# A change to a kernel

A Trainium2 kernel in raw Bass. Each change is traced through the code before it is run; then its result is given, and at the end why.

## The inputs

From the reference program:

~~~python
D_MODEL = 1024
BATCH = 1
SEQ = 256
DEPTH = 2
D_MIX = D_MODEL
GROUP_W = D_MIX // 4
HEAD_DIM = 64
GLA_HEADS = GROUP_W // HEAD_DIM
GLA_GATE_RANK = 16
GLA_GATE_NORMALIZER = 16.0
GLA_CHUNK = 64
FOX_HEADS = GROUP_W // HEAD_DIM
FOX_BLOCK = 128
SSM_HEADS = GROUP_W // HEAD_DIM
SSM_HEAD_DIM = HEAD_DIM
SSM_GROUPS = 2
SSM_STATE = 128
SSM_CONV = 4
SSM_CHUNK = 128
SSM_XBC = GROUP_W + 2 * SSM_GROUPS * SSM_STATE
SC_GROUPS = 4
SC_CONV = 3
D_FF = 2816
EPS = 1e-6
GLA_COLS = 4 * GROUP_W + GLA_GATE_RANK
FOX_COLS = 3 * GROUP_W + FOX_HEADS
SSM_COLS = GROUP_W + SSM_XBC + SSM_HEADS
SC_COLS = 3 * GROUP_W
IN_COLS = GLA_COLS + FOX_COLS + SSM_COLS + SC_COLS
NSA_HEADS = 8
NSA_KV_HEADS = 2
NSA_GROUP = NSA_HEADS // NSA_KV_HEADS
MOBA_HEADS = 8
MIX_WIDTH = (NSA_HEADS + MOBA_HEADS) * HEAD_DIM
ROT_DIM = HEAD_DIM // 4
ROPE_THETA = 500000.0
CMP_LEN = 32
CMP_STRIDE = 16
CMP_HIDDEN = 256
SLC_BLOCK = 64
SLC_TOPN = 16
WINDOW = 512
MOBA_BLOCK = 256
MOBA_TOPK = 3
def setup_inputs(seed=0):
    out = dict(first_inputs(seed))
    for name, value in second_inputs(seed + 1).items():
        if name != "x":
            out[name + "_2"] = value
    return out
def setup_inputs(seed=0):
    import zlib
    import numpy as np
    out = dict(_drawn_inputs(seed))
    spreads = {}
    factors = {'ffn1_norm': 3.231,
     'gla_b_gate': 3.86,
     'gla_norm': 8.0,
     'fox_b_forget': 2.673,
     'fox_q_norm': 6.02,
     'fox_k_norm': 7.46,
     'fox_out_norm': 4.628,
     'ssm_conv_b': 3.214,
     'ssm_norm': 4.972,
     'sc_out_norm': 5.037,
     'ffn2_norm': 5.89,
     'norm_ffn1_2': 8.0,
     'norm_mix_2': 8.0,
     'pos_ck_2': 8.0,
     'pos_cv_2': 18.985,
     'norm_ffn2_2': 8.0,
     'norm_final_2': 7.847}
    for name, (base, spread) in spreads.items():
        noise = np.random.default_rng([zlib.crc32(name.encode()), seed]).standard_normal(out[name].shape)
        drawn = base * np.exp(spread * noise) if base else spread * noise
        out[name] = jnp.asarray(drawn.astype(out[name].dtype))
    for name, factor in factors.items():
        out[name] = (out[name] * factor).astype(out[name].dtype)
    return out
~~~

## The kernel

This version passes the check below. Parts that the changes do not touch are left out, as marked.

~~~python
from contextlib import ExitStack
import numpy as np
import concourse.bass as bass
from concourse import mybir
F32 = mybir.dt.float32
F32R = mybir.dt.float32r
I32 = mybir.dt.int32
ALU = mybir.AluOpType
ACT = mybir.ActivationFunctionType
AX = mybir.AxisListType.X
P = 128
SEQ, D, FF, DEPTH = 256, 1024, 2816, 2
NT = SEQ // P
KD = D // P
GW, HD, H = 256, 64, 4
EPS = 1e-6
# ... lines 17 to 19 left out
RING = 6
AHEAD = 4
STEPS = FF // P
FFN_SLOTS = 3 * STEPS
# ... lines 24 to 34 left out
MIX_W = 16640
SPARE = 8192
# ... lines 37 to 71 left out
    at, out = 0, {}
# ... lines 73 to 76 left out
CON, CON_W = columns([("ident", P), ("negq", P), ("negT", P), ("glam", P), ("greset", 2 * SEQ),
# ... lines 78 to 84 left out
    def add(self, name, bank, by_slot=None, times=1):
# ... lines 86 to 96 left out
    for T in range(NT):
        for half in range(2):
# ... lines 99 to 101 left out
    for T in range(NT):
        for half in range(2):
# ... lines 104 to 121 left out
        for name, bank in AFTER1.get(c, ()):
# ... lines 123 to 147 left out
        for at, name, bank in ((GATES_TURNED, "gatesT", 7), (HID0_TURNED, ("hidT", 0), 7), (KC_DONE, "kc", 4), (CMP_SCORED, "cmp_s", 4),
                               (CMP_TURNED, "cmp_pt", 2), (HID1_TURNED, ("hidT", 1), 0), (VC_DONE, "vc", 1),
                               (CMP_WEIGHED, ("cmp_o", 0), 2), (CMP_WEIGHED, ("cmp_o", 1), 3)):
# ... lines 151 to 157 left out
class Layer:
    def __init__(self, l, blk):
        self.l, self.blk = l, blk
        self.turns = TURNS2 if blk else TURNS1
        pos = positions(MIX2 if blk else MIX1)
        self.pos = pos + [pos[-1] + 1 + n for n in range(RING)]
        self.one = l + 1
        self.deep = l + blk * DEPTH
        self.each = self.deep + 1
        self.slot0 = l * (LAYER2 if blk else LAYER1) + blk * DEPTH * LAYER1
    def bank(self, name):
        b, k, _, _ = self.turns.of[name]
        return b, self.l * self.turns.count[b] + (self.blk * DEPTH * TURNS1.count[b] + k)
    def fulls(self, name):
        b, _, k, _ = self.turns.of[name]
        return self.l * self.turns.fulls[b] + (self.blk * DEPTH * TURNS1.fulls[b] + k)
    def raw_use(self, n):
        place = self.pos[n] % RING
        per = [sum(p % RING == place for p in positions(m)) for m in (MIX1, MIX2)]
        return place, self.l * per[self.blk] + (self.blk * DEPTH * per[0] + sum(p % RING == place for p in self.pos[:n]))
    def splits(self, n):
        return self.slot0 + n + 1 + RING
    def before(self, n):
        p = self.pos[n] - RING
        while p >= 0 and p not in self.pos:
            p -= RING
        return self.pos.index(p) if p >= 0 else p
def build(nc, x_d, w_d, gain_d, last_gain_d, par1_d, par2_d, con_d, out_d):
    with ExitStack() as ctx:
        def sb(name, shape, dt=F32):
            return ctx.enter_context(nc.sbuf_tensor(name, shape, dt))
        def sem(name):
            return ctx.enter_context(nc.semaphore(name))
        raw = sb("raw", [P, RING, SLOT])
        whi = sb("whi", [P, RING, SLOT], F32R)
        wlo = sb("wlo", [P, RING, SLOT], F32R)
        x = sb("x", [P, NT, D])
        xs = sb("xs", [P, NT, D])
        turned = sb("turned", [P, KD, 2, SEQ], F32R)
        thi, tlo = turned[:, :, 0, :], turned[:, :, 1, :]
        gain = sb("gain", [P, 3 * KD])
# ... lines 199 to 203 left out
        con = sb("con", [P, CON_W])
# ... lines 205 to 209 left out
        stat = sb("stat", [P, 256])
        mix = sb("mix", [P, MIX_W])
        kept = mix[:, 0:4 * SEQ].rearrange("p (s c n) -> p s c n", s=2, c=2)
        twin = [ctx.enter_context(nc.psum_tensor(f"twin{b}", [P, 1024], F32)) for b in range(4)]
        tiles = [twin[s][:].rearrange("p (c n) -> p c n", c=2) for s in range(2)]
        bank = [twin[b // 2][:, (b % 2) * 512:(b % 2 + 1) * 512] for b in range(8)]
        def c_(name):
            return con[:, CON[name][0]:CON[name][1]]
# ... lines 218 to 221 left out
        ident = c_("ident")
# ... lines 223 to 243 left out
            ("vsw", 512), ("mv", 1024), ("gate", 64), ("gex", SEQ), ("hidT", 512), ("hid", 128),
            ("hu", 128), ("hk", 64), ("hv", 128), ("hvr", 256), ("kc", 32), ("vcd", 512), ("cs", 256), ("cpT", 256),
            ("P", 1536), ("pt", 1536), ("nm", 8), ("rowsum", 8), ("fac", 8), ("R", 256), ("ywin", 1024),
            ("cmx", 16), ("csum", 16), ("cfac", 16)])
        def m1(name, width):
# ... lines 249 to 256 stand in the diff
        slot_used = sem("slot_used")
# ... lines 258 to 264 stand in the diff
        sg_done = sem("sg_done")
        hf_done = sem("hf_done")
        hhi_done = sem("hhi_done")
        act_own, dve_own = sem("act_own"), sem("dve_own")
        sm_max = sem("sm_max")
        events = {}
        def ev(name):
            if name not in events:
                events[name] = sem(name)
            return events[name]
        def wait_full(eng, L, name):
            b, _, _, by_slot = L.turns.of[name]
            if by_slot is None:
                eng.wait_ge(bank_full[b], L.fulls(name) + 1)
            else:
                eng.wait_ge(slot_used, L.slot0 + (by_slot + 1 + RING))
        def wait_drained(eng, L, name):
            b, k = L.bank(name)
            eng.wait_ge(bank_read[b], k + 2)
        def claim(pe, L, name):
            b, k = L.bank(name)
            pe.wait_ge(bank_read[b], k + 1)
            return bank[b]
        def updated(eng, L, w, T, half):
            if w == 0:
                b, k = L.bank(("R", 0) if (T, half) == (NT - 1, 1) else ("acc", 0, T, half))
                eng.wait_ge(bank_read[b], k + 1)
            else:
                wait_drained(eng, L, ("acc", 0, T, half) if w == 1 else ("wo", T, half))
        def ffn_slot(L, w):
            return AHEAD + (0, FFN_SLOTS, FFN_SLOTS + (MIX2 if L.blk else MIX1))[w]
        def turned_x(w, k):
            return turned[:, k] if w == 0 else early[k // 4][:, k % 4]
        def early_ready(eng, L, w, j):
            if w == 1:
                eng.wait_ge(ev("early_lower"), 4 * L.deep + j + 1)
            else:
                wait_drained(eng, L, ("norm", w, j))
        def gain_of(L, w, k):
            return gain[:, w * KD + k:w * KD + k + 1]
        def psum(L, name):
            return bank[L.bank(name)[0]]
        def full(L, name, ins):
            ins.then_inc(bank_full[L.bank(name)[0]], 1)
        def drained(L, name, ins):
            ins.then_inc(bank_read[L.bank(name)[0]], 1)
# ... lines 311 to 313 left out
            def step(self, ins):
                self.n += 1
                ins.then_inc(self.done, 1)
            def wait(self):
                self.eng.wait_ge(self.done, self.n)
            def link(self, ins):
                self.step(ins)
                self.wait()
        def roped_of(m):
            if m == KSW:
                return m2("kr", 512)
            if m in (Q0, Q1):
                c = (m == Q1) * 512
                return m2("qr", 1024)[:, c:c + 512]
            c = [M0, M1, M2, M3].index(m) * 512
# ... lines 329 to 334 stand in the diff
        @block.sync
        def _(sp):
            def snap(value):
                return value if isinstance(value, int) else sp.snap(value)
            def load(L, n, i=0):
                place, uses = L.raw_use(n)
                slot = snap(L.slot0 + n + RING * i)
                free = snap(L.splits(L.before(n)) + RING * i)
                sp.wait_ge(split_done, free)
                sp.dma_start(raw[:, place, :], w_d[bass.ds(slot, 1)].rearrange("a p n -> (a p) n")).then_inc(s_raw[place], 16)
# ... lines 345 to 353 stand in the diff
                src, width = (par2_d, PAR2_W) if blk else (par1_d, PAR1_W)
                sp.dma_start(par[:, 0:width], src[bass.ds(row, 1)].rearrange("a p n -> (a p) n")).then_inc(s_par, 16)
                for n in range(FFN_SLOTS, FFN_SLOTS + mixer):
                    load(L, n)
# ... lines 358 to 363 stand in the diff
                sp.wait_ge(bank_read[b], used)
# ... lines 365 to 383 stand in the diff
            for place in range(RING):
                sp.wait_ge(s_raw[place], 16 * last_uses(place))
        @block.gpsimd
        def _(pool):
            def split_lo(L, n, i=0):
                place, _ = L.raw_use(n)
                pool.wait_ge(hi_done, L.slot0 + (n + 1) + RING * i)
                nc.gpsimd.tensor_tensor(wlo[:, place, :], raw[:, place, :], whi[:, place, :].bitcast(F32), ALU.subtract).then_inc(split_done, 1)
            pool.sem_inc(split_done, RING)
            for L in layers:
                mixer = MIX2 if L.blk else MIX1
                with pool.Fori(0, FFN_SLOTS // RING) as i:
                    for n in range(RING):
                        split_lo(L, n, i)
                for n in range(FFN_SLOTS, FFN_SLOTS + mixer):
                    split_lo(L, n)
                with pool.Fori(0, FFN_SLOTS // RING) as i:
                    for n in range(RING):
                        split_lo(L, FFN_SLOTS + mixer + n, i)
        @block.tensor
        def _(pe):
            def wait_slot(L, n, i=0):
                pe.wait_ge(split_done, L.splits(n) + RING * i)
            def fm_part(L, n, out, ks, w, start, stop, ready=None, wide=False):
                r = L.pos[n] % RING
                for k in ks:
                    both = turned_x(w, k)
                    if ready is not None and k % 2 == 0:
                        ready(k // 2)
# ... lines 413 to 420 left out
            def fm_tile(L, n, out, i=0, w=0, ready=None, midway=None, wide=False):
                wait_slot(L, n, i)
                fm_part(L, n, out, range(KD // 2), w, True, False, ready, wide)
                if midway is not None:
                    midway()
                fm_part(L, n, out, range(KD // 2, KD), w, False, True, ready, wide).then_inc(slot_used, 1)
            def head(L, w, n, first, second, wide=False):
                ready = lambda j: early_ready(pe, L, w, j)
                low, high = range(KD // 2), range(KD // 2, KD)
                wait_slot(L, n)
                fm_part(L, n, first, low, w, True, False, ready, wide)
# ... lines 432 to 434 left out
                fm_part(L, n, first, high, w, False, True, ready, wide).then_inc(slot_used, 1)
                fm_part(L, n + 1, second, high, w, False, True, None, wide).then_inc(slot_used, 1)
            def root_spread(L, w, name):
                out = claim(pe, L, name)
                pe.wait_ge(ev("root_ready"), 3 * L.deep + w + 1)
                for T in range(NT):
                    mm = pe.matmul(out[:, T * P:(T + 1) * P], stat[:, T:T + 1].to_broadcast([P, P]), ident, start=(T == 0), stop=True,
                                   skip_group_check=True)
                full(L, name, mm)
            def tm_half(L, n, out, T):
# ... lines 445 to 447 left out
                for k in range(KD):
                    r, c = L.pos[n + k // 4] % RING, (k % 4) * GW
                    hi, lo = whi[:, r, c:c + GW], wlo[:, r, c:c + GW]
                    ahi, alo = thi[:, k, T * P:(T + 1) * P], tlo[:, k, T * P:(T + 1) * P]
                    o = out[:, T * GW:(T + 1) * GW]
                    pe.matmul(o, ahi, hi, start=(k == 0), stop=False)
                    pe.matmul(o, alo, hi, start=False, stop=False)
                    mm = pe.matmul(o, ahi, lo, start=False, stop=(k == KD - 1))
                    if T == NT - 1 and k % 4 == 3:
                        mm.then_inc(slot_used, 1)
# ... lines 458 to 460 left out
            def acc_part(L, n, ahi, alo, acc, half, T, first, last):
                r = L.pos[n] % RING
                o = (claim(pe, L, acc(T, half)) if first else psum(L, acc(T, half)))[:]
                hi, lo = whi[:, r, half * 512:(half + 1) * 512], wlo[:, r, half * 512:(half + 1) * 512]
                pe.matmul(o, ahi[:, T * P:(T + 1) * P], hi, start=first, stop=False)
                pe.matmul(o, alo[:, T * P:(T + 1) * P], hi, start=False, stop=False)
                mm = pe.matmul(o, ahi[:, T * P:(T + 1) * P], lo, start=False, stop=last)
                if last and (T, half) != (NT - 1, 1):
                    full(L, acc(T, half), mm)
                return mm
            def acc_slot(L, n, ahi, alo, acc, first=False, i=0):
                wait_slot(L, n, i)
                for half in range(2):
                    for T in range(NT):
                        mm = acc_part(L, n, ahi, alo, acc, half, T, first, False)
                mm.then_inc(slot_used, 1)
            def tail(L, slots, acc, next_norm):
                last = slots[-1][0]
                for half in range(2):
                    for n, ahi, alo, inputs_ready in slots:
                        if half == 0:
                            inputs_ready()
                            wait_slot(L, n)
                        for T in range(NT):
                            mm = acc_part(L, n, ahi, alo, acc, half, T, False, n == last)
                        if half == 1:
                            mm.then_inc(slot_used, 1)
                            if n == slots[0][0]:
# ... lines 489 to 504 stand in the diff
                for j, out in zip((2 * half, 2 * half + 1), outs):
                    for c in range(2):
                        for T in range(NT):
                            k = 2 * j + c
                            mm = pe.transpose(out[:, c * SEQ + T * P:c * SEQ + (T + 1) * P], x[:, T, k * P:(k + 1) * P], ident)
                    full(L, ("norm", w, j), mm)
            def ffn(L, f, next_norm):
                base = f * (FFN_SLOTS + (MIX2 if L.blk else MIX1))
                steps0 = (2 * L.deep + f) * STEPS
                accs = lambda T, half: ("acc", f, T, half)
                def gate_up(n, s, turn, i=0, midway=None, wide=True):
                    b, k = L.bank(("up", f, s))
                    pe.wait_ge(bank_read[b], k + turn + 1)
                    fm_tile(L, base + n, bank[2 * s], i, 2 * f, midway=midway, wide=wide)
                    fm_tile(L, base + n + 1, bank[2 * s + 1], i, 2 * f, wide=wide)
                def h_ready(step, i=0):
                    b, k = L.bank(("up", f, step % 2))
                    pe.wait_ge(bank_read[b], k + step // 2 + 2 + i)
                def down(n, step, i=0, first=False):
                    h_ready(step, i)
                    c = (step % 2) * SEQ
                    acc_slot(L, base + n, hhi[:, c:c + SEQ], hlo[:, c:c + SEQ], accs, first, i)
                head(L, 2 * f, base, bank[0], bank[1], wide=True)
                gate_up(2, 1, 0, midway=lambda: root_spread(L, 2 * f, ("R", f)))
                down(4, 0, first=True)
                with pe.Fori(0, STEPS // 2 - 2) as i:
# ... lines 531 to 536 left out
                slots = []
                for n, step, c in ((FFN_SLOTS - 3, STEPS - 3, SEQ), (FFN_SLOTS - 2, STEPS - 2, 0), (FFN_SLOTS - 1, STEPS - 1, 2 * SEQ)):
                    made = lambda step=step: h_ready(step)
                    slots.append((base + n, hhi[:, c:c + SEQ], hlo[:, c:c + SEQ], made))
                if next_norm is None:
                    last_tail(L, slots, accs)
                else:
                    tail(L, slots, accs, next_norm)
# ... lines 545 to 547 left out
            half_rows = lambda h: slice(HD * h, HD * h + HD)
            def turn_probs(L, p, probs):
                for h in range(2):
                    out = claim(pe, L, ("pt", p, h))
                    wait_drained(pe, L, ("s", p, h))
                    for c in range(3):
                        mm = pe.transpose(out[:, c * P:(c + 1) * P], probs[:, h * 384 + c * P:h * 384 + (c + 1) * P], ident)
# ... lines 555 to 561 left out
            def spread(out, factor, tiles):
                for t in range(tiles):
                    for T in range(NT):
                        for h in range(2):
                            c = t * SEQ + T * P
                            mm = pe.matmul(out[half_rows(h), c:c + P], factor(t, T, h).to_broadcast([P, HD]), ident,
                                           start=(t == 0 and T == 0), stop=True, skip_group_check=True)
                return mm
            def early_tile(L, c, n, out):
                if c in (2, 3):
                    fm_tile(L, n, out, w=1, midway=(lambda: root_spread(L, 1, ("R", "mix"))) if c == 2 else None)
                else:
                    fm_tile(L, n, out, ready=(lambda j: wait_drained(pe, L, ("norm", 1, j))) if c == 4 else None)
            def first_mixer(L):
# ... lines 576 to 585 left out
                def gate_logits():
                    out = claim(pe, L, "gla_z")
                    pe.wait_ge(s_par, 16 * L.deep + 16)
# ... lines 589 to 801 left out
            def second_mixer(L):
# ... lines 803 to 813 left out
                def compress(c, s, n, out):
# ... lines 815 to 825 left out
                    mm.then_inc(slot_used, 1)
# ... lines 827 to 831 left out
                def pair_scores(p):
# ... lines 833 to 837 left out
                    last = 3 + r if kind == "moba" else 1 + r // 2
                    out = [claim(pe, L, ("s", p, h)) for h in range(2)]
                    wait_drained(pe, L, ("rot", ROPED[last]))
# ... lines 841 to 886 left out
                def compressed_scores():
# ... lines 888 to 891 left out
                    pe.matmul(out[:, 0:256], ident, c_("cmpmask"), start=True, stop=False, skip_group_check=True)
# ... lines 893 to 898 left out
                def compressed_turned():
                    out = claim(pe, L, "cmp_pt")
                    pe.wait_ge(ev("cmp_probs"), L.one)
                    for T in range(NT):
                        mm = pe.transpose(out[:, T * P:(T + 1) * P], m2("cs", 256)[:, T * P:(T + 1) * P], ident)
# ... lines 904 to 924 left out
                for c in range(2, MIX2):
# ... lines 926 to 951 left out
                    if c == KC_DONE:
                        pe.wait_ge(s_par, 16 * L.deep + 16)
# ... lines 954 to 957 left out
                        compressed_turned()
                    if c == VC_DONE:
                        compressed_values()
                    if c == CMP_WEIGHED:
# ... lines 962 to 968 stand in the diff
                ffn(L, 0, (L, 1))
                (first_mixer, second_mixer)[L.blk](L)
                ffn(L, 1, (behind[at], 0) if at in behind else None)
        @block.scalar
        def _(act):
            def split_hi(L, n, i=0):
                place, uses = L.raw_use(n)
                act.wait_ge(s_raw[place], 16 * uses + 16 * i + 16)
                act.wait_ge(slot_used, L.slot0 + (L.before(n) + 1 + RING) + RING * i)
                nc.scalar.copy(whi[:, place, :], raw[:, place, :]).then_inc(hi_done, 1)
            def squares(L, w, half):
                for T in range(NT):
                    updated(act, L, w, T, half)
                    h = slice(half * 512, half * 512 + 512)
                    c = P + NT * half + T
                    nc.scalar.activation(xs[:, T, h], x[:, T, h], ACT.Square, scale=D ** -0.5,
                                     accum_out=stat[:, c:c + 1]).then_inc(sq_done, 1)
            def upper_x(L, w, half):
                for j in (2 * half, 2 * half + 1):
                    wait_full(act, L, ("norm", w, j))
                    for c in range(2):
                        k = 2 * j + c
                        nc.scalar.activation(turned_x(w, k)[:, 0, :], psum(L, ("norm", w, j))[:, c * SEQ:(c + 1) * SEQ], ACT.Copy,
                                             scale=gain_of(L, w, k)).then_inc(thi_done, 1)
            def root_kept(L, name):
                wait_full(act, L, name)
                drained(L, name, nc.scalar.copy(root[:], psum(L, name)[:, 0:SEQ]))
            def norm(L, w, soon):
# ... lines 997 to 1008 stand in the diff
                    act.wait_ge(ev("rescaled"), 4 * L.deep + j + 1)
                    nc.scalar.copy(thi[:, 2 * j:2 * j + 2, :], psum(L, ("norm", 1, j))[:].rearrange("p (k n) -> p k n", k=2)).then_inc(ev("upper_again"), 1)
                    if j < 3:
                        split_hi(L, FFN_SLOTS + AHEAD + 1 + j)
            def ffn(L, f, last=False):
                base = f * (FFN_SLOTS + (MIX2 if L.blk else MIX1))
                steps0 = (2 * L.deep + f) * STEPS
                def lower_kept(s, j, up, i=0):
                    act.wait_ge(slot_used, L.slot0 + (base + up + 1 + RING) + RING * i)
                    nc.scalar.copy(kept[:, s], tiles[s][:, :, SEQ:2 * SEQ]).then_inc(lower_done, 1)
                def step(s, j, between, behind, i=0, at=None):
                    c = s * SEQ if at is None else at
                    act.wait_ge(rooted_done, steps0 + (j + 1) + 2 * i)
                    nc.scalar.activation(kept[:, s, 0, :], tiles[s][:, 0, 0:SEQ], ACT.Silu).then_inc(sg_done, 1)
                    for n in between:
                        split_hi(L, base + n, i)
                    act.wait_ge(hf_done, steps0 + (j + 1) + 2 * i)
                    nc.scalar.copy(hhi[:, c:c + SEQ], tiles[s][:, 1, 0:SEQ]).then_inc(hhi_done, 1)
                    for n in behind:
                        split_hi(L, base + n, i)
# ... lines 1029 to 1033 left out
                with act.Fori(0, STEPS // 2 - 2) as i:
# ... lines 1035 to 1040 left out
                step(0, STEPS - 2, (n - 2,), (n - 1,) if last else (n - 1, n))
                step(1, STEPS - 1, (), () if last else (n + 1, n + 2), at=2 * SEQ)
            def first_mixer(L, own):
                xbcs = m1("xbcs", 6 * SEQ).rearrange("p (t n) -> p t n", t=6)
                def take(name, dst, src, func=ACT.Copy):
# ... lines 1046 to 1052 left out
                def with_squares(name, copy, square, done, source, scale=1.0):
                    wait_full(act, L, name)
                    nc.scalar.activation(square, source, ACT.Square).then_inc(done, 1)
                    drained(L, name, nc.scalar.activation(copy, source, ACT.Copy, scale=scale))
# ... lines 1057 to 1059 left out
                def pair_exps(t):
                    act.wait_ge(sm_max, L.l * 2 + (t + 1))
                    for e in range(2):
                        S, pr = psum(L, ("s", t, e)), m1("P", 1536)[:, (2 * t + e) * 384:(2 * t + e + 1) * 384]
                        for T, cols in ((0, slice(0, P)), (1, slice(P, 3 * P))):
                            f = T * 4 + t * 2 + e
                            ins = nc.scalar.activation(pr[:, cols], S[:, cols], ACT.Exp, bias=m1("nm", 8)[:, f:f + 1], accum_out=m1("rowsum", 8)[:, f:f + 1])
# ... lines 1067 to 1070 left out
                act.wait_ge(s_par, 16 * L.deep + 16)
                normalised(L)
                for c in range(MIX1):
# ... lines 1074 to 1112 left out
                    if c == 12:
# ... lines 1114 to 1116 left out
                        nc.scalar.activation(bank[7][:, 0:SEQ], m1("rows", 6 * SEQ)[:, 2 * SEQ:3 * SEQ], ACT.Exp).then_inc(ev("rows_e"), 1)
# ... lines 1118 to 1121 left out
                    if c == 14:
# ... lines 1123 to 1125 left out
                        nc.scalar.activation(m1("enb", 512), gb, ACT.Exp, scale=1.0 / 16).then_inc(ev("gla_exp"), 1)
# ... lines 1127 to 1138 left out
            def second_mixer(L, own):
# ... lines 1140 to 1143 left out
                def taken(m):
# ... lines 1145 to 1156 left out
                    elif m == GATES:
                        drained(L, ("ip", m), nc.scalar.activation(m2("gex", SEQ)[0:HD, :], out[0:HD, 0:SEQ], ACT.Exp, scale=-1.0))
                    else:
                        drained(L, ("ip", m), nc.scalar.copy(keep[m], out[:]))
                def pair_exps(p):
                    act.wait_ge(sm_max, DEPTH * 2 + L.l * PAIRS + (p + 1))
                    for h in range(2):
                        S = psum(L, ("s", p, h))
                        pr = m2("P", 1536)[:, (p % 2 * 2 + h) * 384:(p % 2 * 2 + h + 1) * 384]
                        for T, cols in ((0, slice(0, P)), (1, slice(P, 3 * P))):
                            f = p % 2 * 4 + T * 2 + h
                            ins = nc.scalar.activation(pr[:, cols], S[:, cols], ACT.Exp, bias=m2("nm", 8)[:, f:f + 1],
# ... lines 1169 to 1172 left out
                def hidden_exp(c):
                    act.wait_ge(ev(f"gelu_in{c}"), L.one)
                    part = lambda ap: ap.rearrange("p (t n) -> p t n", n=32)[:, :, 0:2 * NCMP]
                    nc.scalar.activation(part(psum(L, ("hidT", c))[:, 128:192]), part(m2("hu", 128)[:, c * 64:c * 64 + 64]), ACT.Exp,
                                         scale=-2.0 * 0.044715 * (2.0 / np.pi) ** 0.5).then_inc(ev(f"gelu_e{c}"), 1)
                for c in range(MIX2):
# ... lines 1179 to 1184 left out
                    if c >= AHEAD:
                        split_hi(L, FFN_SLOTS + c + AHEAD)
# ... lines 1187 to 1196 left out
                    if c - 1 == CMP_SCORED:
                        wait_drained(act, L, "cmp_s")
                        nc.scalar.activation(m2("cs", 256), m2("cs", 256), ACT.Exp, scale=SCALE).then_inc(ev("cmp_exp"), 1)
# ... lines 1200 to 1202 left out
                    if c == 28:
                        act.wait_ge(slot_used, L.slot0 + (FFN_SLOTS + LAST[MV1] + 1 + RING))
                        wait_drained(act, L, ("o", 9))
                        upper(0, 4, y_moba[:, 0:512])
                    if c == 30:
                        wait_drained(act, L, ("o", 11))
                        upper(1, 6, y_moba[:, 512:1024])
                    if c - 1 == CMP_WEIGHED:
# ... lines 1211 to 1225 stand in the diff
                nc.scalar.preload_act_table_set("silu_and_others")
                norm(L, 2, ())
                ffn(L, 1, at not in behind)
            for T in range(NT):
                for half in range(2):
                    end = layers[-1]
# ... lines 1232 to 1237 stand in the diff
                v, vh, t = (sums[:, c:c + n] for c in (32, 64, 96))
                own.step(dve.tensor_scalar(v, sums[:, 0:n], 1.0 / count, EPS, ALU.mult, ALU.add))
                own.step(dve.tensor_scalar(vh, sums[:, 0:n], -0.5 / count, -0.5 * EPS, ALU.mult, ALU.add))
                own.wait()
                own.link(dve.tensor_scalar(t.bitcast(I32), v.bitcast(I32), 1, None, ALU.logical_shift_right))
                own.link(dve.tensor_scalar(out.bitcast(I32), t.bitcast(I32), -1.0, float(0x5f3759df), ALU.mult, ALU.add))
                for step in range(3):
                    own.link(dve.tensor_tensor(t, vh, out, ALU.mult))
                    own.link(dve.tensor_tensor(t, t, out, ALU.mult))
                    if step < 2 or after is None:
                        ins = dve.scalar_tensor_tensor(out, t, 1.5, out, ALU.add, ALU.mult)
                    else:
                        own.link(dve.scalar_tensor_tensor(v, t, 1.5, out, ALU.add, ALU.mult))
                        ins = dve.tensor_tensor(out, v, after, ALU.mult)
# ... lines 1252 to 1265 stand in the diff
                own.step(dve.tensor_scalar(vh, v, -0.5, None, ALU.mult))
                own.link(dve.tensor_scalar(t.bitcast(I32), v.bitcast(I32), 1, None, ALU.logical_shift_right))
                own.link(dve.tensor_scalar(y.bitcast(I32), t.bitcast(I32), -1.0, float(0x5f3759df), ALU.mult, ALU.add))
                for step in range(3):
                    own.link(dve.tensor_tensor(t, vh, y, ALU.mult))
                    own.link(dve.tensor_tensor(t, t, y, ALU.mult))
                    if step < 2:
                        own.link(dve.scalar_tensor_tensor(y, t, 1.5, y, ALU.add, ALU.mult))
                dve.scalar_tensor_tensor(y, t, 1.5, y, ALU.add, ALU.mult).then_inc(ready, 1)
            def lower_x(L, w, half):
                for j in (2 * half, 2 * half + 1):
                    dve.wait_ge(thi_done, 28 * L.deep + ((0, 8, 20)[w] + 2 * j + 2))
                    for c in range(2):
                        k = 2 * j + c
                        xhi, xlo = (turned_x(w, k)[:, i, :] for i in range(2))
                        ins = dve.scalar_tensor_tensor(xlo, psum(L, ("norm", w, j))[:, c * SEQ:(c + 1) * SEQ], gain_of(L, w, k),
# ... lines 1282 to 1284 left out
                    else:
                        drained(L, ("norm", w, j), ins)
            def add_to_x(L, name, factor, half, tiles=range(NT)):
                for T in tiles:
                    wait_full(dve, L, name(T, half))
                    part = x[:, T, half * 512:(half + 1) * 512]
                    drained(L, name(T, half), dve.scalar_tensor_tensor(part, psum(L, name(T, half))[:], factor, part, ALU.mult, ALU.add))
            def norm(L, own, w, added=None):
                for half in range(2):
# ... lines 1294 to 1300 stand in the diff
                    out = psum(L, ("norm", 1, j))
                    for c in range(2):
                        part = out[:, c * SEQ:(c + 1) * SEQ]
                        ins = dve.scalar_tensor_tensor(part, part, gain_of(L, 1, 2 * j + c), root[:], ALU.mult, ALU.mult)
                    ins.then_inc(ev("rescaled"), 1)
                def lower(j):
                    dve.wait_ge(ev("upper_again"), 4 * L.deep + j + 1)
                    drained(L, ("norm", 1, j), dve.tensor_tensor(tlo[:, 2 * j:2 * j + 2, :], psum(L, ("norm", 1, j))[:].rearrange("p (k n) -> p k n", k=2),
# ... lines 1309 to 1317 left out
            def ffn(L, f):
                base = f * (FFN_SLOTS + (MIX2 if L.blk else MIX1))
                steps0 = (2 * L.deep + f) * STEPS
                def step(s, j, up, i=0, at=None, wide=True):
                    c = s * SEQ if at is None else at
                    both, gate, h = tiles[s][:, :, 0:SEQ], kept[:, s, 0, :], tiles[s][:, 1, 0:SEQ]
                    if wide:
                        dve.wait_ge(lower_done, (2 * L.deep + f) * (STEPS - 1) + (j + 1) + 2 * i)
                        dve.tensor_tensor(both, both, kept[:, s], ALU.add).then_inc(summed, 1)
                        dve.wait_ge(summed, (2 * L.deep + f) * (STEPS - 1) + (j + 1) + 2 * i)
                    else:
                        dve.wait_ge(slot_used, L.slot0 + (base + up + 1 + RING) + RING * i)
                    if j == 0:
                        wait_drained(dve, L, ("R", f))
                    dve.tensor_tensor(both, both, root[:].unsqueeze(1).to_broadcast([P, 2, SEQ]), ALU.mult).then_inc(rooted_done, 1)
                    dve.wait_ge(sg_done, steps0 + (j + 1) + 2 * i)
                    dve.tensor_tensor(h, gate, h, ALU.mult).then_inc(hf_done, 1)
                    dve.wait_ge(hhi_done, steps0 + (j + 1) + 2 * i)
                    dve.tensor_tensor(hlo[:, c:c + SEQ], h, hhi[:, c:c + SEQ].bitcast(F32), ALU.subtract).then_inc(bank_read[2 * s + 1], 1)
                step(0, 0, 1)
                step(1, 1, 3)
                with dve.Fori(0, STEPS // 2 - 2) as i:
# ... lines 1340 to 1345 left out
            def set_masks():
                dve.wait_ge(s_rest, 16)
                dve.tensor_copy(identR[:], ident)
# ... lines 1349 to 1366 left out
            def first_mixer(L, own):
# ... lines 1368 to 1371 left out
                dve.wait_ge(s_par, 16 * L.deep + 16)
# ... lines 1373 to 1492 left out
                def lower(b, hi, lo):
                    own.wait()
                    dve.wait_ge(thi_done, 28 * L.deep + (16 + BRANCHES.index(b) + 1))
# ... lines 1496 to 1522 left out
                for c in range(MIX1):
# ... lines 1524 to 1576 left out
                    if c == 28:
# ... lines 1578 to 1582 left out
                        acc = m1("fT", 1024)[:, 512:1024]
                        drained(L, ("ip", DV), convolve(own, [acc[:, t * SEQ:(t + 1) * SEQ] for t in range(2)], [out[:, t * SEQ:(t + 1) * SEQ] for t in range(2)],
# ... lines 1585 to 1607 left out
            def second_mixer(L, own):
                two = lambda ap: ap.rearrange("p (t n) -> p t n", t=2)
                dve.wait_ge(s_par, 16 * L.deep + 16)
# ... lines 1611 to 1710 left out
                def remainders_of_y(i, at, source):
                    dve.wait_ge(thi_done, 28 * L.deep + (16 + i + 1))
                    return dve.tensor_tensor(tlo[:, at:at + 2, :], source.rearrange("p (k n) -> p k n", k=2), thi[:, at:at + 2, :].bitcast(F32),
                                             ALU.subtract)
                for c in range(MIX2):
# ... lines 1716 to 1764 left out
                    if c in (20, 22):
                        wait_drained(dve, L, ("o", 7))
                        at = slice((c - 20) * 256, (c - 20) * 256 + 512)
# ... lines 1768 to 1782 left out
                        for j in range(2):
                            out = psum(L, ("cmp_o", j))
                            drained(L, ("cmp_o", j), remainders_of_y(2 + j, 2 * j, out[:]))
            dve.memset(ones[:], 1.0).then_inc(ones_set, 1)
# ... lines 1787 to 1793 stand in the diff
                ffn(L, 0)
                norm(L, own, 1, (L, lambda T, half: ("acc", 0, T, half), 0.5))
                (first_mixer, second_mixer)[L.blk](L, own)
                norm(L, own, 2, (L, lambda T, half: ("wo", T, half), 1.0))
                ffn(L, 1)
# ... lines 1799 to 1814 stand in the diff
        con[:, CON[name][0]:CON[name][1]] = value
    p, c = np.arange(P)[:, None], np.arange(P)[None, :]
    put("ident", p == c)
    put("negq", np.where(c <= p, 0, NEG))
# ... lines 1819 to 1824 left out
    for at, picks in ((1, ((0, 0, 1), (1, -1, 0))), (3, ((2, 0, 1), (3, -1, 0))), (5, ((2, 1, 0), (3, 0, 1))), (7, ((0, 1, 0), (1, 0, 1)))):
# ... lines 1826 to 1830 left out
    n, T = np.arange(16)[None, None, None, :], np.arange(NT)[None, :, None, None]
# ... lines 1832 to 1844 left out
    return con
# ... lines 1846 to 1858 left out
def scattered(columns):
    out = np.zeros((D, P), np.float32)
    for at, col in columns:
# ... lines 1862 to 1879 left out
def second_mixer_slots(w_in, w_ck1, w_cv1, w_out):
    q, kv, gates, moba = np.split(w_in, [512, 1280, 1304], axis=1)
    q = q.reshape(D, 2, 4, HD)
    k_cmp, v_cmp, k_slc, v_slc, k_win, v_win = (kv[:, i * P:(i + 1) * P] for i in range(6))
    fm = lambda w: fm_slot(np.ascontiguousarray(w))
    by_branch = gates.reshape(D, 8, 3).transpose(0, 2, 1).reshape(D, 24)
# ... lines 1886 to 1960 left out
~~~

## The check

Each version is built for the chip and then run in the instruction-level simulator with its race detector on. The run must end, and the outputs must be finite and agree with the reference within bounds. A version can fail by a data race, a semaphore race, a deadlock, NaN or inf, wrong values, a read of memory that it has not written, or a refusal by the build. The simulator fills memory that was never written with NaN and refuses most reads of bytes that still belong to an earlier tile.

## Change 1, to the kernel above

~~~diff
--- before.py
+++ after.py
@@ -249,8 +249,9 @@
             return mix[:, M1_[name]:M1_[name] + width]
         def m2(name, width):
             return mix[:, M2_[name]:M2_[name] + width]
+        s_x = [sem(f"x_loaded{half}") for half in range(2)]
         s_rest = sem("rest_of_con_loaded")
-        s_x, s_con, s_par, s_gain, s_out = sem("x_loaded"), sem("con_loaded"), sem("par_loaded"), sem("gain_loaded"), sem("out_stored")
+        s_con, s_par, s_gain, s_out = sem("con_loaded"), sem("par_loaded"), sem("gain_loaded"), sem("out_stored")
         s_raw = [sem(f"raw_loaded{i}") for i in range(RING)]
         hi_done = sem("hi_done")
         split_done = sem("split_done")
@@ -258,7 +259,6 @@
         bank_full = [sem(f"bank_full{b}") for b in range(8)]
         bank_read = [sem(f"bank_read{b}") for b in range(8)]
         sq_done = sem("sq_done")
-        xs_ready = sem("xs_ready")
         ones_set = sem("ones_set")
         thi_done = sem("thi_done")
         lower_done, summed, rooted_done = sem("lower_done"), sem("summed"), sem("rooted_done")
@@ -329,6 +329,7 @@
             return m2("mr", 2048)[:, c:c + 512]
         y_sum = xs[:].rearrange("p t n -> p (t n)")[:, 0:1024]
         y_moba = xs[:].rearrange("p t n -> p (t n)")[:, 1024:2048]
+        last_gain = mix[:, SPARE:SPARE + D]
         layers = [Layer(l, blk) for blk in range(2) for l in range(DEPTH)]
         behind = dict(zip(range(len(layers)), layers[1:]))
         block = ctx.enter_context(nc.Block())
@@ -345,9 +346,16 @@
             def layer(l, blk):
                 L = Layer(l, blk)
                 mixer = MIX2 if blk else MIX1
-                with sp.Fori(0, FFN_SLOTS // RING) as i:
+                begun = L.deep == 0
+                if begun:
                     for n in range(RING):
-                        load(L, n, i)
+                        load(L, n)
+                        if n < 2:
+                            half = slice(n * 512, n * 512 + 512)
+                            sp.dma_start(x[:, :, half], x_d[:, :, half]).then_inc(s_x[n], 16)
+                with sp.Fori(0, FFN_SLOTS // RING - begun) as i:
+                    for n in range(RING):
+                        load(L, n, i + begun)
                 row = snap(l + 0)
                 done = snap(L.slot0 + RING)
                 sp.wait_ge(slot_used, done)
@@ -358,6 +366,10 @@
                 with sp.Fori(0, FFN_SLOTS // RING) as i:
                     for n in range(RING):
                         load(L, FFN_SLOTS + mixer + n, i)
+                if L.deep == 2 * DEPTH - 1:
+                    mixed = snap(L.slot0 + FFN_SLOTS + mixer + RING)
+                    sp.wait_ge(slot_used, mixed)
+                    sp.dma_start(last_gain, last_gain_d).then_inc(s_par, 16)
                 row = snap(L.deep + 1)
                 b, k = L.bank(("norm", 2, KD // 2 - 1))
                 used = snap(k + 2)
@@ -365,19 +377,13 @@
                 sp.dma_start(gain[:], gain_d[bass.ds(row, 1)].rearrange("a p n -> (a p) n")).then_inc(s_gain, 16)
             def last_uses(place):
                 return (sum(p % RING == place for p in positions(MIX1)) + sum(p % RING == place for p in positions(MIX2))) * DEPTH
-            sp.dma_start(x[:], x_d).then_inc(s_x, 16)
-            sp.dma_start(ident, con_d[:, 0:P]).then_inc(s_con, 16)
-            sp.dma_start(gain[:], gain_d[0]).then_inc(s_gain, 16)
             for blk in range(2):
                 for l in range(DEPTH):
                     layer(l, blk)
-            last = Layer(DEPTH, 1)
-            sp.wait_ge(slot_used, last.slot0 + RING)
-            sp.dma_start(mix[:, SPARE:SPARE + D], last_gain_d).then_inc(s_par, 16)
             for T in range(NT):
                 for half in range(2):
                     cols = slice(half * 512, half * 512 + 512)
-                    sp.wait_ge(xs_ready, 2 * T + half + 1)
+                    sp.wait_ge(ev(("left_ready", "right_ready")[half]), T + 1)
                     sp.dma_start(out_d[:, T, cols], xs[:, T, cols]).then_inc(s_out, 16)
             sp.wait_ge(s_out, 2 * NT * 16)
             sp.wait_ge(s_gain, 16 * (2 * DEPTH + 1))
@@ -489,16 +495,19 @@
                                 x_turned(*next_norm, 0)
             def last_tail(L, slots, acc):
                 last = slots[-1][0]
-                for T in range(NT):
-                    for n, ahi, alo, inputs_ready in slots:
-                        if T == 0:
-                            inputs_ready()
-                            wait_slot(L, n)
-                        for half in range(2):
-                            mm = acc_part(L, n, ahi, alo, acc, half, T, False, n == last)
-                        if T == NT - 1:
+                for n, ahi, alo, inputs_ready in slots:
+                    inputs_ready()
+                    wait_slot(L, n)
+                    for half in range(2):
+                        acc_part(L, n, ahi, alo, acc, half, 0, False, n == last)
+                for half in range(2):
+                    for n, ahi, alo, _ in slots:
+                        mm = acc_part(L, n, ahi, alo, acc, half, NT - 1, False, n == last)
+                        if half == 1:
                             mm.then_inc(slot_used, 1)
             def x_turned(L, w, half):
+                if L.deep + w == 0:
+                    pe.wait_ge(s_x[half], 16)
                 for T in range(NT):
                     updated(pe, L, w, T, half)
                 outs = [claim(pe, L, ("norm", w, j)) for j in (2 * half, 2 * half + 1)]
@@ -962,7 +971,6 @@
                         compressed_weighted()
             pe.sem_inc(slot_used, RING)
             pe.wait_ge(s_con, 16)
-            pe.wait_ge(s_x, 16)
             pe.wait_ge(ones_set, 1)
             x_turned(layers[0], 0, 0)
             for at, L in enumerate(layers):
@@ -997,12 +1005,18 @@
                 if w == 0:
                     act.wait_ge(s_gain, 16 * L.deep + 16)
                 upper_x(L, w, 0)
-                for n in soon:
+                for n in soon[0:1]:
                     split_hi(L, n)
                 squares(L, w, 0)
+                for n in soon[1:2]:
+                    split_hi(L, n)
                 upper_x(L, w, 1)
                 squares(L, w, 1)
+                for n in soon[2:]:
+                    split_hi(L, n)
                 split_hi(L, ffn_slot(L, w))
+                if L.deep + w == 0:
+                    nc.scalar.dma_start(con[:, P:CON_W], con_d[:, P:CON_W]).then_inc(s_rest, 16)
             def normalised(L):
                 root_kept(L, ("R", "mix"))
                 for j in range(KD // 2):
@@ -1211,15 +1225,14 @@
                         for j in range(2):
                             act.wait_ge(ev("y_summed"), L.l * 2 + (j + 1))
                             upper(2 + j, 2 * j, psum(L, ("cmp_o", j))[:])
-            for n in range(AHEAD):
-                split_hi(Layer(0, 0), n)
-            nc.scalar.dma_start(con[:, P:CON_W], con_d[:, P:CON_W]).then_inc(s_rest, 16)
+            nc.scalar.dma_start(ident, con_d[:, 0:P]).then_inc(s_con, 16)
+            nc.scalar.dma_start(gain[:], gain_d[0]).then_inc(s_gain, 16)
             nc.scalar.preload_act_table_set("silu_and_others")
-            act.wait_ge(s_x, 16)
+            split_hi(layers[0], 0)
             own = Own(act, act_own)
             for at, L in enumerate(layers):
                 mixer = MIX2 if L.blk else MIX1
-                norm(L, 0, () if at == 0 else (AHEAD - 1,))
+                norm(L, 0, (1, 2, 3) if at == 0 else (AHEAD - 1,))
                 ffn(L, 0)
                 norm(L, 1, (FFN_SLOTS + AHEAD - 1,))
                 (first_mixer, second_mixer)[L.blk](L, own)
@@ -1232,6 +1245,9 @@
                     wait_drained(act, end, ("acc", 1, T, half))
                     h, c = slice(half * 512, half * 512 + 512), P + NT * half + T
                     nc.scalar.activation(xs[:, T, h], x[:, T, h], ACT.Square, scale=D ** -0.5, accum_out=stat[:, c:c + 1]).then_inc(sq_done, 1)
+                act.wait_ge(ev("last_root"), T + 1)
+                cols = slice(512, D)
+                nc.scalar.activation(xs[:, T, cols], xs[:, T, cols], ACT.Copy, scale=stat[:, T:T + 1]).then_inc(ev("right_ready"), 1)
         @block.vector
         def _(dve):
             def inverse_root(own, out, sums, n, count, after=None):
@@ -1252,14 +1268,13 @@
                     if step < 2:
                         own.link(ins)
                 return ins
-            def roots(own, squares_done, ready, scratch, tiles=range(NT)):
+            def roots(own, squares_done, ready):
                 dve.wait_ge(sq_done, squares_done)
-                n, first = len(tiles), tiles[0]
-                zero, v, t, vh = (scratch[:, 2 * i:2 * i + n] for i in range(4))
-                y = stat[:, first:first + n]
+                zero, v, t, vh = (bank[7][:, 2 * i:2 * i + NT] for i in range(4))
+                y = stat[:, 0:NT]
                 own.link(dve.memset(zero, 0.0))
-                for T in tiles:
-                    own.step(dve.scalar_tensor_tensor(v[:, T - first:T - first + 1], zero[:, 0:1], stat[:, P + T:P + T + 1], stat[:, P + NT + T:P + NT + T + 1],
+                for T in range(NT):
+                    own.step(dve.scalar_tensor_tensor(v[:, T:T + 1], zero[:, 0:1], stat[:, P + T:P + T + 1], stat[:, P + NT + T:P + NT + T + 1],
                                                       ALU.add, ALU.add))
                 own.wait()
                 own.link(dve.tensor_scalar(v, v, EPS, None, ALU.add))
@@ -1294,7 +1309,7 @@
                     if added is not None:
                         add_to_x(*added, half)
                     lower_x(L, w, half)
-                roots(own, L.deep * (6 * NT) + (w + 1) * 2 * NT, ev("root_ready"), bank[7])
+                roots(own, L.deep * (6 * NT) + (w + 1) * 2 * NT, ev("root_ready"))
             def normalised(L):
                 wait_drained(dve, L, ("R", "mix"))
                 def scaled(j):
@@ -1787,7 +1802,6 @@
             for b in range(8):
                 dve.sem_inc(bank_read[b], 1)
             dve.wait_ge(s_con, 16)
-            dve.wait_ge(s_x, 16)
             own = Own(dve, dve_own)
             norm(layers[0], own, 0)
             for at, L in enumerate(layers):
@@ -1799,16 +1813,28 @@
                 if at in behind:
                     norm(behind[at], own, 0, (L, lambda T, half: ("acc", 1, T, half), 0.5))
             end = layers[-1]
-            last_gain = mix[:, SPARE:SPARE + D]
             for T in range(NT):
                 for half in range(2):
                     add_to_x(end, lambda T, half: ("acc", 1, T, half), 0.5, half, (T,))
-                roots(own, 2 * DEPTH * 6 * NT + 2 * (T + 1), ev("last_root"), bank[4], (T,))
-                dve.wait_ge(ev("last_root"), T + 1)
                 dve.wait_ge(s_par, 16 * 2 * DEPTH + 16)
                 for half in range(2):
+                    dve.wait_ge(sq_done, 2 * DEPTH * 6 * NT + 2 * T + half + 1)
                     cols = slice(half * 512, half * 512 + 512)
-                    dve.scalar_tensor_tensor(xs[:, T, cols], x[:, T, cols], stat[:, T:T + 1], last_gain[:, cols], ALU.mult, ALU.mult).then_inc(xs_ready, 1)
+                    own.step(dve.tensor_tensor(xs[:, T, cols], x[:, T, cols], last_gain[:, cols], ALU.mult))
+                v, t, vh = (stat[:, 8 * i + 8:8 * i + 9] for i in range(3))
+                y = stat[:, T:T + 1]
+                own.link(dve.scalar_tensor_tensor(v, stat[:, P + T:P + T + 1], EPS, stat[:, P + NT + T:P + NT + T + 1], ALU.add, ALU.add))
+                own.step(dve.tensor_scalar(vh, v, -0.5, None, ALU.mult))
+                own.link(dve.tensor_scalar(t.bitcast(I32), v.bitcast(I32), 1, None, ALU.logical_shift_right))
+                own.link(dve.tensor_scalar(y.bitcast(I32), t.bitcast(I32), -1.0, float(0x5f3759df), ALU.mult, ALU.add))
+                for step in range(3):
+                    own.link(dve.scalar_tensor_tensor(t, y, vh, y, ALU.mult, ALU.mult))
+                    if step < 2:
+                        own.link(dve.scalar_tensor_tensor(y, t, 1.5, y, ALU.add, ALU.mult))
+                dve.scalar_tensor_tensor(y, t, 1.5, y, ALU.add, ALU.mult).then_inc(ev("last_root"), 1)
+                dve.wait_ge(ev("last_root"), T + 1)
+                cols = slice(0, 512)
+                dve.tensor_scalar(xs[:, T, cols], xs[:, T, cols], y, None, ALU.mult).then_inc(ev("left_ready"), 1)
 def constants():
     con = np.zeros((P, CON_W), np.float32)
     def put(name, value):
~~~

### Trace

1. Hunks in order.
 - `s_x` becomes two semaphores, one per column half. `xs_ready` goes.
 - `last_gain = mix[:, SPARE:SPARE + D]` is named early (columns 8192 to 9215).
 - SP: the first six raw loads are peeled, the x halves go between them, and the loop has `FFN_SLOTS // RING - begun` trips with `i + begun`.
 - SP: the `last_gain` load moves into layer deep 3. The ident and gain loads leave SP. Stores wait on `left_ready` / `right_ready`.
 - PE: `last_tail` is reordered, `x_turned` waits on `s_x[half]`, and the common `s_x` wait goes.
 - ACT: `soon` is spread over the norm, the `s_rest` DMA follows norm 0, and ident and gain are loaded from ACT. ACT also scales the right half of the output.
 - DVE: `roots` loses its scratch and tiles arguments, the `s_x` wait goes, and the final root is written inline in `stat` columns 8, 16, 24.

2. Peeled loads. For n=0, `before(0)` is -6, so the wait is 0-6+1+6=1; for n=5 it is 6. `pool.sem_inc(split_done, RING)` gives 6, so all six pass. The loop has 66//6-1=10 trips. Trip 0 uses i+1=1: slots 6 to 11, waiting on split_done 7 to 12. The last trip uses 10: slots 60 to 65. Other layers subtract False and run 11 trips. Slot order and the `s_raw` counts per place are as before.

3. Does anything read x before it lands? The half loads write columns 0:512 and 512:1024. PE waits `s_x[half]` before transposing `x[:, T, k * P:(k + 1) * P]`; half 0 has k=0..3, columns 0 to 511, and half 1 the rest. ACT reads x in `squares(L, w, half)`, after `upper_x` of the same half, whose `wait_full` on ("norm", 0, j) follows those transposes. DVE first touches x in `add_to_x`, after accumulators produced by PE. The removed waits are covered through `bank_full`. The call of `x_turned` for half 1 is in left-out lines of `head`; its own wait travels with it.

4. ident and gain. PE and DVE wait `s_con` 16. ACT waits `s_gain` 16 before `upper_x`, and DVE reads gain only after `thi_done`. Can SP's next gain load meet the first wait? SP waits for the drain of ("norm", 2, 3), long after ACT passed 16. The total is 1+4 loads, 80, which equals `16 * (2 * DEPTH + 1)`. Closed.

5. Norm order on ACT, first layer. Split 0 comes before the norm; then upper half 0, split 1, squares 0, split 2, upper half 1, squares 1, split 3, split 4. `hi_done` still counts in slot order, so Pool's `hi_done` waits match. Could upper half 1 wait on PE, which waits on a later split? `head` uses slots 0 and 1 only, and both are split before upper half 1. Splits 2 to 4 need `slot_used` of at most 5, and PE gives 6 at the start. Other calls pass at most one entry, which `soon[0:1]` takes at its old place.

6. `s_rest`. The DMA is issued after split 4. The printed wait is in `set_masks`, whose call is left out. The printed DVE prelude through `norm(layers[0], own, 0)` does not call it directly, and up to this DMA ACT needs PE transposes, raw loads, the gain load and norm drains. A DVE wait after its first norm cannot block these. The same semaphore still guards the bytes.

7. `last_gain` load. L.deep==3 is the last layer. Is mix still live at 8192? SP has already waited on split_done for its last loads: the final one needs the split of FFN slot 59 of the second FFN. That follows Pool, ACT `split_hi`, and PE's use of slot 53. ACT in that FFN has also waited `hf_done` from DVE. So ACT, PE and DVE have all left the mixer, and the explicit `mixed` wait is weaker still. `kept` is columns 0:1024, disjoint. What remains is `early`, read by `turned_x(2, k)` during this FFN. Its definition is left out, so whether it overlaps columns 8192 to 9215 cannot be read here. The old load waited for every slot, which would have hidden an overlap. No printed line shows one.

8. `s_par` reaches 80 with the fifth load, and DVE waits `16 * 2 * DEPTH + 16` = 80. Earlier waits were at most 64 and precede the load by step 7.

9. `last_tail`. For T=0, each of three slots waits for inputs and split, then feeds both halves, and the last gives `full` for (0,0) and (0,1). Then T=1 half 0 over all slots gives full (1,0). T=1 half 1 increments `slot_used` once per slot, three in slot order, and the last is the final matmul of accumulator (1,1), whose completion is counted by slot. Groups lie in separate accumulators, with first=False throughout. The Trainium skill's PSUM page says matmuls start and complete in program order, so the last increment is a sound signal. The delayed releases serve no later load, since no slot follows.

10. Final part, T=0. DVE adds both halves, and ACT squares each after `wait_drained`. Four layers give sq_done 4*12=48; DVE waits 49 then 50, and for T=1 51 and 52. After each wait DVE overwrites the xs half that ACT's Square had written, so that WAW is ordered. The sums are `stat[:, 128+T]` and `stat[:, 130+T]`, matching c = P+NT*half+T, plus EPS.

11. Arithmetic. vh=-0.5v; each round has t=(y*vh)*y and y=(t+1.5)*y, three rounds as before. The Trainium skill's Vector engine page warns that the DRAIN does not make same-engine read-after-write safe. `own.link` waits between all dependent steps; vh by `step` is covered by the next `link`. The last y increments `last_root`, and DVE waits T+1 before using y as a scalar. The xs products by `own.step` are covered by the following `link`.

12. Right half. ACT waits `last_root` T+1, which follows DVE's waited xs write and y, then scales columns 512:1024 with a `[P,1]` scale, the same operand form as `gain_of`. The line stands inside the T loop. Cycle? DVE's T=0 root needs only T=0 squares; ACT then moves to T=1, whose accumulators DVE drains. The second `last_root` needs squares that ACT issues after its first wait. No cycle and no ambiguous wait.

13. Stores wait T+1 on the semaphore of the writer of that half, left DVE and right ACT. The T=1 Square writes `xs[:, 1]`, never the rows being stored for T=0. `stat` 8, 16, 24 replace bank 4 and lie apart from columns 0:2 and 128:132. PE's last root spread of `stat` finished before ACT's root copy. The semaphore count grows by two; the total is not printed.

14. Every printed chain closes. The riskiest new access is the early `last_gain` write into mix during the second FFN. It is ordered after the mixer by the split_done waits, but an overlap with `early` cannot be excluded from the printed code. The forecast is a pass, with that data race as the main alternative.

Verdict before the run: it passes the check (chance of passing: 80 in 100).

### Result

The version passed the check.

## Why change 1 passed

A near version failed with a semaphore race:

~~~text
SemaphoreRace: DVE (I-11565) waits for semaphore $101 x_loaded >= 16, which can be met by SP (I-54) (incremented it to 16) and also by SP (I-57) (incremented it to 32): on hardware the wait may pass after either.
~~~

From that version to this one:

~~~diff
--- before.py
+++ after.py
@@ -250,6 +250,7 @@
         def m2(name, width):
             return mix[:, M2_[name]:M2_[name] + width]
+        s_x = [sem(f"x_loaded{half}") for half in range(2)]
         s_rest = sem("rest_of_con_loaded")
-        s_x, s_con, s_par, s_gain, s_out = sem("x_loaded"), sem("con_loaded"), sem("par_loaded"), sem("gain_loaded"), sem("out_stored")
+        s_con, s_par, s_gain, s_out = sem("con_loaded"), sem("par_loaded"), sem("gain_loaded"), sem("out_stored")
         s_raw = [sem(f"raw_loaded{i}") for i in range(RING)]
         hi_done = sem("hi_done")
@@ -352,5 +353,5 @@
                         if n < 2:
                             half = slice(n * 512, n * 512 + 512)
-                            sp.dma_start(x[:, :, half], x_d[:, :, half]).then_inc(s_x, 16)
+                            sp.dma_start(x[:, :, half], x_d[:, :, half]).then_inc(s_x[n], 16)
                 with sp.Fori(0, FFN_SLOTS // RING - begun) as i:
                     for n in range(RING):
@@ -507,5 +508,5 @@
             def x_turned(L, w, half):
                 if L.deep + w == 0:
-                    pe.wait_ge(s_x, 16 * half + 16)
+                    pe.wait_ge(s_x[half], 16)
                 for T in range(NT):
                     updated(pe, L, w, T, half)
@@ -1802,5 +1803,4 @@
                 dve.sem_inc(bank_read[b], 1)
             dve.wait_ge(s_con, 16)
-            dve.wait_ge(s_x, 16)
             own = Own(dve, dve_own)
             norm(layers[0], own, 0)
~~~

The delicate place is the split load of `x`. SP issues two DMAs, one per column half, and does not wait for the first before it issues the second. Each now signals its own semaphore, `.then_inc(s_x[n], 16)`. PE waits `pe.wait_ge(s_x[half], 16)` before it transposes that half, so only one DMA can meet each wait.

ACT and DVE need no wait of their own. ACT squares a half of `x` after `wait_full` on the transposes of that half. DVE first writes `x` in `add_to_x`, on results that PE made later.

The near version sent both loads to one `s_x`. DVE's `dve.wait_ge(s_x, 16)` could be met by SP (I-54), which took it to 16, and by SP (I-57), which took it to 32. The PE wait `16 * half + 16` for half 0 had the same likely fault, though the message names only the DVE wait. In the kernel before the change one DMA loaded all of `x`, so 16 had one meaning.

The message states the rule. The Trainium skill's DMA page gives its ground: two DMAs in flight on one semaphore can fill a count before the first has fully landed, because their engines finish independently.

On a chip. No chip run of this version is shown, and a pass in the simulator leaves that open.

The trace in hindsight. The forecast was right. Step 3 decided it: it pairs each half's load with PE's wait and follows the removed waits through `bank_full`. It never says why two semaphores are needed, which is the fault of the near version. Steps 5, 6 and 7 leaned on left-out lines: where `head` turns half 1, where `set_masks` is called, and where `early` lies. The pass settles, for the checker, the doubt of step 7 about `last_gain` against `early`, and the semaphore total left open in step 13. Recounted: 7 to 12 for the first loop trip, 80 for `s_par`, 49 to 52 for `sq_done`, and two more semaphores net all hold.

To carry over. When one DMA is split into two that are in flight together, check that each has its own semaphore, or that every wait on a shared one counts both, and that every engine that waited on the old one either waits on the right new one or is ordered behind an engine that does.
